# A change to a kernel

A Trainium2 kernel in raw Bass. Each change is traced through the code before it is run; then its result is given, and at the end why.

## The inputs

From the reference program:

~~~python
D_MODEL = 1024
BATCH = 1
SEQ = 256
DEPTH = 1
N_META = 16
CONV_CH = D_MODEL
CONV_WIDTH = 31
RET_HEADS = 4
RET_DK = 256
RET_DV = 512
RET_CHUNK = 128
ROPE_BASE = 10000.0
COLS_CONV = 2 * CONV_CH
COLS_Q = RET_HEADS * RET_DK
COLS_K = RET_HEADS * RET_DK
COLS_V = RET_HEADS * RET_DV
COLS_G = RET_HEADS * RET_DV
COLS_GATE = 2 * D_MODEL
PROJ_COLS = COLS_CONV + COLS_Q + COLS_K + COLS_V + COLS_G + COLS_GATE
N_EXPERTS = 32
TOP_K = 4
D_EXPERT = D_MODEL
SWIGLU_LIMIT = 7.0
SWIGLU_ALPHA = 1.702
EXPERT_BLOCK = 128
EPS = 1e-5
kernel_name = "hybrid_conv_retention_moe_block"
_drawn_inputs = setup_inputs
def setup_inputs(seed: int = 0) -> dict:
    key = jax.random.key(seed)
    ks = jax.random.split(key, 24)
    f32 = jnp.float32
    nrm = lambda k, shape, scale: jax.random.normal(k, shape, f32) * scale
    gain = lambda k, shape: 1.0 + 0.02 * jax.random.normal(k, shape, f32)
    return {
        "x": jax.random.normal(ks[0], (BATCH, SEQ, D_MODEL), f32),
        "meta_tokens": nrm(ks[1], (N_META, D_MODEL), 1.0),
        "norm_mix_w": gain(ks[2], (DEPTH, D_MODEL)),
        "w_in": nrm(ks[3], (DEPTH, D_MODEL, PROJ_COLS), D_MODEL ** -0.5),
        "conv_dw_w": nrm(ks[4], (DEPTH, CONV_WIDTH, CONV_CH), CONV_WIDTH ** -0.5),
        "conv_dw_b": nrm(ks[5], (DEPTH, CONV_CH), 0.02),
        "conv_ln_w": gain(ks[6], (DEPTH, CONV_CH)),
        "conv_ln_b": nrm(ks[7], (DEPTH, CONV_CH), 0.02),
        "w_conv_out": nrm(ks[8], (DEPTH, CONV_CH, D_MODEL), CONV_CH ** -0.5),
        "b_conv_out": nrm(ks[9], (DEPTH, D_MODEL), 0.02),
        "ret_gn_w": gain(ks[10], (DEPTH, RET_HEADS * RET_DV)),
        "w_ret_out": nrm(ks[11], (DEPTH, RET_HEADS * RET_DV, D_MODEL), (RET_HEADS * RET_DV) ** -0.5),
        "w_mix_out": nrm(ks[12], (DEPTH, D_MODEL, D_MODEL), D_MODEL ** -0.5),
        "norm_ffn_w": gain(ks[13], (DEPTH, D_MODEL)),
        "w_router": nrm(ks[14], (DEPTH, D_MODEL, N_EXPERTS), D_MODEL ** -0.5),
        "b_router": nrm(ks[15], (DEPTH, N_EXPERTS), 0.01),
        "w_gate_up": nrm(ks[16], (DEPTH, N_EXPERTS, D_MODEL, 2 * D_EXPERT), D_MODEL ** -0.5),
        "b_gate_up": nrm(ks[17], (DEPTH, N_EXPERTS, 2 * D_EXPERT), 0.02),
        "w_down": nrm(ks[18], (DEPTH, N_EXPERTS, D_EXPERT, D_MODEL), D_EXPERT ** -0.5),
        "b_down": nrm(ks[19], (DEPTH, N_EXPERTS, D_MODEL), 0.02),
        "norm_final_w": gain(ks[20], (D_MODEL,)),
    }
def setup_inputs(seed=0):
    import zlib
    import numpy as np
    out = dict(_drawn_inputs(seed))
    spreads = {}
    factors = {'b_gate_up': 5.497, 'b_down': 6.367, 'norm_final_w': 2.958}
    for name, (base, spread) in spreads.items():
        noise = np.random.default_rng([zlib.crc32(name.encode()), seed]).standard_normal(out[name].shape)
        drawn = base * np.exp(spread * noise) if base else spread * noise
        out[name] = __import__('jax').numpy.asarray(drawn.astype(out[name].dtype))
    for name, factor in factors.items():
        out[name] = (out[name] * factor).astype(out[name].dtype)
    return out
~~~

## The kernel

This version passes the check below. Parts that the changes do not touch are left out, as marked.

~~~python
from contextlib import ExitStack
import concourse.bass as bass
from concourse import mybir
F32 = mybir.dt.float32
I32 = mybir.dt.int32
U32 = mybir.dt.uint32
R32 = mybir.dt.float32r
BF16 = mybir.dt.bfloat16
ALU = mybir.AluOpType
ACT = mybir.ActivationFunctionType
AX_X = mybir.AxisListType.X
P = 128
D = 1024
KC = D // P
META = 16
REAL = 256
TT = REAL // P
TALL = META + REAL
TAPS = 31
PADL = TAPS - 1 - META
HEADS = 4
DK = 256
# ... lines 23 to 34 stand in the diff
EPS = 1e-5
LIMIT = 7.0
# ... lines 37 to 41 left out
        self.eng, self.sem, self.base, self.n = eng, sem, 0, 0
# ... lines 43 to 45 left out
    def wait(self, back=0):
# ... lines 47 to 53 left out
def build_block(nc, a, out):
    with ExitStack() as ctx:
        def sb(name, shape, dt=F32):
            return ctx.enter_context(nc.sbuf_tensor(name, shape, dt))
        def sem(name):
            return ctx.enter_context(nc.semaphore(name))
        pb = ctx.enter_context(nc.psum_tensor("pb", [P, 8, 512], F32))
        ring = sb("ring", [P, 6, KC, UNIT])
# ... lines 62 to 65 left out
        ubuf = sb("ubuf", [P, KC * (PADL + TALL)])
        scratch = sb("scratch", [P, 11268])
        whi = sb("whi", [P, HS, HW], R32)
        wlo = sb("wlo", [P, HS, HW], R32)
        bias3 = sb("bias3", [P, 3 * D], BF16)
        pick_e = sb("pick_e", [P, SLOTS], BF16)
        eid = sb("eid", [P, SLOTS])
        par = sb("par", [P, NPAR])
        ident = sb("ident", [P, P])
        ones = sb("ones", [P, P])
        before = sb("before", [P, P])
        iota_s = sb("iota_s", [P, SLOTS])
# ... lines 78 to 81 left out
        stat = sb("stat", [P, 24])
        wt = sb("wt", [P, 32, 2])
        topi = sb("topi", [P, TT, 8], U32)
        onehot = sb("onehot", [P, TT, SLOTS], BF16)
        table = sb("table", [1, MAXB + 1], I32)
        nblocks = sb("nblocks", [1, 2], I32)
# ... lines 88 to 90 left out
        upad = ubuf[:, :].rearrange("p (a b) -> p a b", a=KC)
        yret = ubuf[:, 0:KC * REAL].rearrange("p (a b) -> p a b", a=KC)
        pair_at = [0]
        def pair_of(rows, n):
            views = [parts[0:rows, pair_at[0] + c * n:pair_at[0] + (c + 1) * n] for c in range(2)]
# ... lines 96 to 107 stand in the diff
            n = 1
            for s in shape:
                n *= s
            v = flat[:, at[0]:at[0] + n]
# ... lines 112 to 137 left out
        junk1 = dflat[:, 5 * D + 384:6 * D + 384]
        sq = flat[:, 0:KC * REAL].rearrange("p (a b) -> p a b", a=KC)
        sga = rT[:, 0:KC, :]
        sgb = rT[:, KC:2 * KC, :]
        rflat = rT[:, :, :].rearrange("p a b -> p (a b)")
# ... lines 143 to 154 stand in the diff
        lg, mask, gdense, slot = (tmp(TT, NE) for _ in range(4))
        top, topf, gate4 = tmp(TT, 8), tmp(TT, TOPK), tmp(TT, TOPK)
        assert at[0] <= 4096
        xres = flat[:, 4096:4096 + TT * D].rearrange("p (a b) -> p a b", a=TT)
        x3 = flat[:, 8192:8192 + PARTS * TT * D // 2].bitcast(BF16).rearrange("p (q a b) -> p q a b", q=PARTS, a=TT)
# ... lines 160 to 167 left out
        e_in = [sem(f"e_in{s}") for s in range(6)]
# ... lines 169 to 188 left out
            sem(n) for n in ("yr_done", "sga_done", "sgb_done", "gb_done", "vm_done", "merged"))
# ... lines 190 to 223 stand in the diff
        RET = ((4, 5), (2, 5), (0, 9), (4, 6))
        GATES = ((2, 6), (0, 10), (4, 7), (2, 7))
        CONV = ((0, 11), (4, 8))
        MIX = ((2, 8), (4, 9))
# ... lines 228 to 235 stand in the diff
            def load(s, src, u):
                cols_ = slice(u * UNIT, u * UNIT + UNIT) if isinstance(u, int) else bass.ds(u * UNIT, UNIT)
                sp.dma_start(ring[:, s, :, :], src[:, :, cols_]).then_inc(landed[s], 16)
            xr = a["x"][0].rearrange("(t p) n -> p t n", p=P)
            sp.dma_start(hm[0:META, :], a["meta_tokens"]).then_inc(meta_in, 16)
            sp.dma_start(hx[:, 0, :], xr[:, 0, :]).then_inc(x_in, 16)
            sp.dma_start(wmb, a["norm_mix_w"][0:1, :].to_broadcast([P, D])).then_inc(wmb_in, 16)
            sp.dma_start(hx[:, 1, :], xr[:, 1, :]).then_inc(x_in, 16)
# ... lines 244 to 256 left out
            sp.wait_ge(m_lop, 16)
            load(1, w_in, U_G + 1)
            with sp.Fori(0, HEADS - 1) as h:
                sp.wait_ge(m_lop, 6 * h + 18)
                load(2, w_in, h + (U_Q + 1))
                sp.wait_ge(m_lop, 6 * h + 20)
                load(3, w_in, h + (U_K + 1))
                sp.wait_ge(m_lov, 6 * h + 2)
                load(4, w_in, 2 * h + (U_V + 2))
                sp.wait_ge(m_lov, 6 * h + 4)
                load(5, w_in, 2 * h + (U_V + 3))
                sp.wait_ge(m_lov, 6 * h + 6)
# ... lines 269 to 281 stand in the diff
                    load(slots + c, srcs[c], units[c])
# ... lines 283 to 292 left out
            pair(CONV[1][0], (w_co, w_co), (2, 3), 46, 44)
# ... lines 294 to 334 stand in the diff
                sp.dma_start(outr[:, t, :], osb[:, t, :]).then_inc(out_in, 16)
            sp.wait_ge(out_in, 16 * TT)
        @block.gpsimd
        def _(pool):
            pool.memset(ident[:, :], 0.0).then_inc(consts, 1)
            pool.memset(ones[:, :], 1.0).then_inc(consts, 1)
            pool.memset(before[:, :], 1.0).then_inc(consts, 1)
# ... lines 342 to 360 left out
            for t in range(3):
                rows = META if t == 2 else P
# ... lines 363 to 386 left out
            def head(h, last):
# ... lines 388 to 407 left out
                rsqrt(stat[:, 18:20], stat[:, 16:18], 2).then_inc(gp_done, 1)
# ... lines 409 to 414 left out
            rsqrt(stat[:, 18:20], stat[:, 16:18], TT).then_inc(lnp_done, 1)
            for g in range(UC):
                m_low(GATES[g][0] + 1, 1, 2 * (M_GATES + 2 * g) + 3)
            for t in range(TT):
                pool.wait_ge(vr_done, 4 + t)
# ... lines 420 to 440 stand in the diff
        @block.tensor
        def _(pe):
            def copyT(o, i, n):
                return pe.transpose(o, i, ident[0:n, 0:n])
# ... lines 445 to 580 left out
            for t in range(TT):
# ... lines 582 to 584 left out
                                    start=(k == 0), stop=(k == KC - 1))
# ... lines 586 to 595 stand in the diff
                    for n in range(PARTS * TT):
# ... lines 597 to 640 stand in the diff
            gather()
            pe.wait_ge(h2_done, 4)
            for t in range(TT):
                for c in range(2):
                    pe.matmul(pb[:, 2 * t + c, :], ident[:, :], hx[:, t, c * 512:(c + 1) * 512],
# ... lines 646 to 704 stand in the diff
            rows = {0: a["conv_dw_w"][0].rearrange("w (c p) -> (w c) p", p=P)}
            sc.dma_start(prow[:, 0, :], rows[0][0:P, :]).then_inc(par_in, 16)
            sc.dma_start(prow[0:TAPS * KC - P, 1, :], rows[0][P:TAPS * KC, :]).then_inc(par_in, 16)
# ... lines 708 to 711 left out
            for t in range(3):
# ... lines 713 to 719 left out
                sc.activation(junk1[0:rows_, :], hm[0:META, :] if t == 2 else hx[:, t, :], ACT.Square,
                              accum_out=stat[0:rows_, t:t + 1]).then_inc(sq_done, 1)
# ... lines 722 to 838 left out
            for t in range(TT):
                sc.wait_ge(xn_done, 4 + t)
                sc.activation(x3[:, 0, t, :], xn2[:, t, :], ACT.Copy).then_inc(x3_rdy, 1)
            for t in range(TT):
                sc.wait_ge(x2t, t + 1)
                sc.activation(xn2T[:, :, t * P:(t + 1) * P],
                              pb[:, 4 + 2 * t:6 + 2 * t, :].rearrange("p b (k n) -> p (b k) n", n=P),
                              ACT.Copy).then_inc(x2e, 1)
            sc.wait_ge(xr_rdy, 1)
            sc.activation(x3[:, 1, :, :], xres[:, :, :], ACT.Copy).then_inc(x3_rdy, 1)
            for t in range(TT):
                sc.wait_ge(shift_done, t + 1)
# ... lines 851 to 907 stand in the diff
                    sc.wait_ge(sq_done, 5 + t)
                sc.activation(junk2, pb[:, 2 * t:2 * t + 2, :].rearrange("p a b -> p (a b)"), ACT.Square,
                              accum_out=stat[:, t:t + 1]).then_inc(sq_done, 1)
        @block.vector
        def _(dve):
            def variance(t, rows, n):
                dve.wait_ge(sq_done, n)
                dve.tensor_scalar(stat[0:rows, 3 + t:4 + t], stat[0:rows, t:t + 1], 1.0 / D, EPS, ALU.mult,
                                  ALU.add).then_inc(vr_done, 1)
            dve.memset(bias3[3 * NE:P, :], 0.0).then_inc(zeroed, 1)
# ... lines 918 to 922 left out
            for t in range(3):
                rows = META if t == 2 else P
# ... lines 925 to 928 left out
            for t in range(3):
                dve.wait_ge(colse, t + 1)
                if t < 2:
                    src = pb[:, 4 + 2 * t:6 + 2 * t, :].rearrange("p b (k n) -> p (b k) n", n=P)
                    tok = slice(META + t * P, META + (t + 1) * P)
                else:
                    src = pb[:, 1, 0:KC * META].rearrange("p (k n) -> p k n", n=META)
# ... lines 936 to 1124 left out
            half = MAXB // 2
# ... lines 1126 to 1132 left out
            dve.memset(table[0:1, 0:1], 0).then_inc(table_done, 1)
            dve.tensor_copy(table[0:1, 1:MAXB + 1], tabf[0:1, :]).then_inc(table_done, 1)
            dve.tensor_scalar(nblocks[:, 1:2], pend[0:1, NE - 1:NE], -1.0, None, ALU.add).then_inc(table_done, 1)
            dve.tensor_copy(nblocks[:, 0:1], pend[0:1, NE - 1:NE]).then_inc(table_done, 1)
# ... lines 1137 to 1151 stand in the diff
                do(dve.tensor_scalar(gate4[:, t, :], gate4[:, t, :], stat[:, 12 + t:13 + t], None, ALU.mult))
                do(dve.tensor_tensor(hot4[:, t], hot4[:, t], gate4[:, t, :].rearrange("p (k o) -> p k o", o=1)
# ... lines 1154 to 1232 stand in the diff
                dve.wait_ge(pow_done, 6 + t)
                dve.scalar_tensor_tensor(out=osb[:, t, :], in0=pb[:, 2 * t:2 * t + 2, :].rearrange("p a b -> p (a b)"),
                                         scalar=stat[:, 6 + t:7 + t], in1=nwb[:, 1, :], op0=ALU.mult,
                                         op1=ALU.mult).then_inc(out_rdy, 1)
NAMES = ["x", "meta_tokens", "norm_mix_w", "w_in", "conv_dw_w", "conv_dw_b", "conv_ln_w", "conv_ln_b", "w_conv_out",
         "b_conv_out", "ret_gn_w", "w_ret_out", "w_mix_out", "norm_ffn_w", "w_router", "b_router", "w_gate_up",
         "b_gate_up", "w_down", "b_down", "norm_final_w"]
def shape_tables():
# ... lines 1241 to 1243 left out
    ang = (inv[:, None] * np.arange(TALL, dtype=f)[None, :]).astype(f)
    lg = np.log1p(-np.exp2(-5.0 - np.arange(HEADS)))
    n = np.arange(TALL)[None, :] - np.arange(P)[:, None]
    dec = np.where(n[:, None, :] >= 0, np.exp(lg[None, :, None] * np.maximum(n, 0)[:, None, :]), 0.0) * DK ** -0.5
# ... lines 1248 to 1253 stand in the diff
    from concourse.bass_utils import run_bass_kernel_spmd as run
# ... lines 1255 to 1261 stand in the diff
    out = nc.dram_tensor("out_0", (1, REAL, D), F32, kind="ExternalOutput").ap()
    build_block(nc, aps, out)
    return run(nc, [arrays], core_ids=[0]).results[0]["out_0"]
~~~

## The check

Each version is built for the chip and then run in the instruction-level simulator with its race detector on. The run must end, and the outputs must be finite and agree with the reference within bounds. A version can fail by a data race, a semaphore race, a deadlock, NaN or inf, wrong values, a read of memory that it has not written, or a refusal by the build. The simulator fills memory that was never written with NaN and refuses most reads of bytes that still belong to an earlier tile.

## Change 1, to the kernel above

~~~diff
--- before.py
+++ after.py
@@ -23,12 +23,12 @@
 DV = 512
 VC = DV // P
 UNIT = 256
+HID = 512
 NE = 32
 TOPK = 4
 SLOTS = 64
 MAXB = 48
-STEPS = D // UNIT
-HALVES = 6
+LOADS = 12
 HW = KC * UNIT // 2
 HS = 4
 PARTS = 3
@@ -96,12 +96,11 @@
             pair_at[0] += 2 * n
             return views
         nhi, nlo = (v.rearrange("p (k n) -> p k n", k=KC) for v in pair_of(P, KC * TALL))
-        pair_at[0] = 0
-        xhi, xlo = (v.rearrange("p (k n) -> p k n", k=KC) for v in pair_of(P, KC * SLOTS))
-        ahi, alo = (v.rearrange("p (k n) -> p k n", k=2) for v in pair_of(P, 2 * SLOTS))
-        yhi, ylo = pair_of(SLOTS, D)
-        gslot = stat[0:SLOTS, 21:22]
-        hotT = pair_of(SLOTS, REAL)[0]
+        gslot = stat[:, 21:22]
+        xT = ubuf[:, 0:512].rearrange("p (k n) -> p k n", k=KC)
+        actT = ubuf[:, 512:1024].rearrange("p (s c n) -> p s c n", s=2, c=4)
+        ysb = ubuf[:, 1024:1536]
+        hotT = ubuf[:, 1536:1536 + REAL]
         flat = scratch[:, :]
         at = [0]
         def tmp(*shape):
@@ -143,12 +142,12 @@
         lnd = flat[:, KC * REAL:(KC + 1) * REAL].rearrange("p (t n) -> p t n", t=TT)
         brows = rflat[0:3 * NE, 0:3 * D]
         gatehot = flat[:, 0:TT * SLOTS].rearrange("p (a b) -> p a b", a=TT)
-        hg = flat[0:SLOTS, 256:256 + UNIT]
-        hu = flat[0:SLOTS, 512:512 + UNIT]
-        sig = flat[0:SLOTS, 768:768 + UNIT]
-        act = flat[0:SLOTS, 1024:1024 + UNIT]
-        gates = flat[0:SLOTS, 1280:1280 + REAL]
+        hg = flat[0:SLOTS, 256:256 + HID]
+        hu = flat[0:SLOTS, 768:768 + HID]
+        sig = flat[0:SLOTS, 1280:1280 + HID]
+        gates = flat[:, 1792:1792 + REAL]
         pick = flat[:, 2048:3072]
+        act = pick[0:SLOTS, :].rearrange("p (s n) -> p s n", s=2)
         at[0] = 3072
         wr = tmp(KC, NE)
         brb, nblk, pend = tmp(NE), tmp(NE), tmp(NE)
@@ -190,34 +189,26 @@
         h2_done, x2t, x2e, lgt, route = sem("h2_done"), sem("x2t"), sem("x2e"), sem("lgt"), sem("route")
         shift_done, wt_done, route_step = sem("shift_done"), sem("wt_done"), sem("route_step")
         exp_done, rank_done, table_done = sem("exp_done"), sem("rank_done"), sem("table_done")
+        rank_step = sem("rank_step")
         w_used = sem("w_used")
-        hi_done = sem("hi_done")
-        lo_v, lo_p = sem("lo_v"), sem("lo_p")
         lgt_read = sem("lgt_read")
+        hid_done = sem("hid_done")
         min_rdy, clip_rdy, sig_rdy, prod_rdy, act_rdy = (
             sem(n) for n in ("min_rdy", "clip_rdy", "sig_rdy", "prod_rdy", "act_rdy"))
-        turned, ahi_rdy, alo_rdy = sem("turned"), sem("ahi_rdy"), sem("alo_rdy")
-        yhi_rdy, ylo_rdy, ght_done, gslot_rdy, hotT_rdy = (
-            sem(n) for n in ("yhi_rdy", "ylo_rdy", "ght_done", "gslot_rdy", "hotT_rdy"))
-        hot_rdy, gathered, xhi_rdy, xlo_rdy = sem("hot_rdy"), sem("gathered"), sem("xhi_rdy"), sem("xlo_rdy")
-        gh_rdy, sel_rdy, slot_step = sem("gh_rdy"), sem("sel_rdy"), sem("slot_step")
+        turned, at_rdy = sem("turned"), sem("at_rdy")
+        down_done, y_rdy, scat_done = sem("down_done"), sem("y_rdy"), sem("scat_done")
+        ght_done, gslot_rdy, hotT_rdy = sem("ght_done"), sem("gslot_rdy"), sem("hotT_rdy")
+        hot_rdy, gathered, xt_rdy = sem("hot_rdy"), sem("gathered"), sem("xt_rdy")
+        gh_rdy, sel_rdy, sel_used, slot_step = sem("gh_rdy"), sem("sel_rdy"), sem("sel_used"), sem("slot_step")
         zeroed, x3_rdy, xr_rdy, b3_step = sem("zeroed"), sem("x3_rdy"), sem("xr_rdy"), sem("b3_step")
         acc_done, fin, out_rdy, out_in = sem("acc_done"), sem("fin"), sem("out_rdy"), sem("out_in")
         w_in = a["w_in"][0].rearrange("(k p) n -> p k n", p=P)
         w_co = a["w_conv_out"][0].rearrange("(k p) n -> p k n", p=P)
         w_ro = a["w_ret_out"][0].rearrange("(k p) n -> p k n", p=P)
         w_mo = a["w_mix_out"][0].rearrange("(k p) n -> p k n", p=P)
-        w_gu = a["w_gate_up"][0]
-        w_dn = a["w_down"][0]
-        LAST = slice(0, HW // 2)
-        def gate_src(e, q, up):
-            c0 = (D if up else 0) + q * UNIT
-            return w_gu[bass.ds(e, 1), :, c0:c0 + UNIT].rearrange("o (k p) n -> p (o k) n", p=P)
-        def down_src(e, q):
-            return w_dn[bass.ds(e, 1), q * UNIT:(q + 1) * UNIT, :].rearrange("o (k p) n -> p (o k) n", p=P)
-        def lo_count(b, k):
-            q, h = divmod(k, HALVES)
-            return 20 * b + (5 * q + h + 1) if h < 4 else 8 * b + (2 * q + h - 3)
+        w_gu, w_dn = a["w_gate_up"], a["w_down"]
+        def expert_src(e, of, i):
+            return of[bass.ds(e, 1), i, :, :].rearrange("o p n -> p (o n)")
         UC = D // UNIT
         U_A, U_B = 0, UC
         U_Q, U_K, U_V, U_G, U_GA, U_GB = 2 * UC, 3 * UC, 4 * UC, 6 * UC, 8 * UC, 9 * UC
@@ -228,8 +219,8 @@
         M_HEADS, M_GATES = 2 * UC, 2 * UC + 6 * HEADS
         def m_raw(s, c):
             return ring[:, s, :, :].rearrange("p a b -> p (a b)")[:, c * HW:(c + 1) * HW]
-        def raw_half(k):
-            return ring[:, k // 2 % 6, :, :].rearrange("p a b -> p (a b)")[:, k % 2 * HW:(k % 2 + 1) * HW]
+        def unit_at(n):
+            return ring[:, n % 6, :, :].rearrange("p a b -> p (a b)").rearrange("p (k n) -> p k n", k=2)
         block = ctx.enter_context(nc.Block())
         @block.sync
         def _(sp):
@@ -269,13 +260,8 @@
                 load(0, w_in, 2 * h + (U_G + 2))
                 sp.wait_ge(m_lop, 6 * h + 22)
                 load(1, w_in, 2 * h + (U_G + 3))
-            def unit(e_prev, e, j):
-                q, kind = divmod(j, 3)
-                dst = ring[:, j % 6, :, :]
-                if kind == 2:
-                    dst = dst.rearrange("p a b -> p (a b)").rearrange("p (a b) -> p a b", a=2)
-                src = gate_src(e, q, kind) if kind < 2 else down_src(e if q else e_prev, q - 1 if q else STEPS - 1)
-                sp.dma_start(dst, src).then_inc(e_in[j % 6], 16)
+            def unit(n, e, of, i):
+                sp.dma_start(ring[:, n % 6, :, :].rearrange("p a b -> p (a b)"), expert_src(e, of, i)).then_inc(e_in[n % 6], 16)
             def pair(slots, srcs, units, full_a, full_b):
                 for c in range(2):
                     sp.wait_ge(a_full if c == 0 or not full_b else b_full, full_b if c and full_b else full_a)
@@ -294,41 +280,44 @@
             pair(MIX[0][0], (w_mo, w_mo), (0, 1), 48, 46)
             sp.wait_ge(a_full, 50)
             sp.wait_ge(b_full, 48)
-            unit(0, 0, 0)
-            unit(0, 0, 1)
+            unit(0, 0, w_gu, 0)
+            unit(1, 0, w_gu, 1)
             pair(MIX[1][0], (w_mo, w_mo), (2, 3), 52, 50)
             sp.dma_start(wr, a["w_router"][0].rearrange("(k p) n -> p k n", p=P)).then_inc(rout_in, 16)
             sp.dma_start(brb, a["b_router"][0:1, :].to_broadcast([P, NE])).then_inc(rout_in, 16)
             sp.dma_start(nwb[:, 0, :], a["norm_ffn_w"][0:1, :].to_broadcast([P, D])).then_inc(nwb_in, 16)
             sp.dma_start(nwb[:, 1, :], a["norm_final_w"].rearrange("(o n) -> o n", o=1)[0:1, :]
                          .to_broadcast([P, D])).then_inc(nwb_in, 16)
-            def slot_free(b, j):
-                k = 2 * (j - 6) + 1
-                if j % 3 == 2:
-                    sp.wait_ge(w_used, 24 * b + (HS + k + 1))
-                else:
-                    sp.wait_ge(lo_v, lo_count(b, k))
             sp.wait_ge(a_full, 54)
-            unit(0, 0, 2)
-            unit(0, 0, 3)
+            unit(2, 0, w_gu, 2)
+            unit(3, 0, w_gu, 3)
             sp.wait_ge(b_full, 52)
-            unit(0, 0, 4)
-            unit(0, 0, 5)
+            unit(4, 0, w_gu, 4)
+            unit(5, 0, w_gu, 5)
             sp.wait_ge(table_done, 4)
             nb = sp.value_load(nblocks[0:1, 0:1], min_val=NE, max_val=MAXB - 1)
             before_last = sp.value_load(nblocks[0:1, 1:2], min_val=NE - 1, max_val=MAXB - 2)
+            def reload(b, i, e, of, j):
+                sp.wait_ge(w_used, LOADS * b + (i - 1))
+                unit(4 + i, e, of, j)
             with sp.Fori(0, before_last) as b:
                 e0 = sp.value_load(table[0:1, bass.ds(b + 1, 1)], min_val=0, max_val=NE - 1)
                 e1 = sp.value_load(table[0:1, bass.ds(b + 2, 1)], min_val=0, max_val=NE - 1)
-                for j in range(6, 18):
-                    slot_free(b, j)
-                    unit(e0, e0 if j < 12 else e1, j % 12)
+                for i in (2, 3):
+                    reload(b, i, e0, w_gu, 4 + i)
+                for i in (4, 5):
+                    reload(b, i, e0, w_dn, i - 4)
+                for i in (6, 7, 8, 9):
+                    reload(b, i, e1, w_gu, i - 6)
+                for i in (10, 11):
+                    reload(b, i, e0, w_dn, i - 8)
+                for i in (12, 13):
+                    reload(b, i, e1, w_gu, i - 8)
             el = sp.value_load(table[0:1, bass.ds(nb, 1)], min_val=0, max_val=NE - 1)
-            for j in range(6, 12):
-                slot_free(before_last, j)
-                unit(el, el, j)
-            slot_free(before_last, 14)
-            unit(el, el, 2)
+            for i in (2, 3):
+                reload(before_last, i, el, w_gu, 4 + i)
+            for i in (4, 5, 6, 7):
+                reload(before_last, i, el, w_dn, i - 4)
             outr = out[0].rearrange("(t p) n -> p t n", p=P)
             for t in range(TT):
                 sp.wait_ge(out_rdy, t + 1)
@@ -420,21 +409,6 @@
                 rsqrt(stat[:, 6 + t:7 + t], stat[:, 3 + t:4 + t], 1).then_inc(pow_done, 1)
             pool.wait_ge(x3_rdy, TT + 1)
             pool.tensor_tensor(xres[:, :, :], xres[:, :, :], x3[:, 1, :, :], ALU.subtract).then_inc(xr_rdy, 1)
-            pool.wait_ge(table_done, 4)
-            nb = pool.value_load(nblocks[0:1, 0:1], min_val=NE, max_val=MAXB - 1)
-            def low(b, k):
-                cols_ = slice(HW // 2, HW) if k % HALVES == 5 else slice(0, HW)
-                pool.wait_ge(hi_done, 24 * b + (k + 1))
-                pool.tensor_tensor(wlo[:, k % HS, cols_], raw_half(k)[:, cols_], whi[:, k % HS, cols_].bitcast(F32),
-                                   ALU.subtract).then_inc(lo_p, 1)
-            with pool.Fori(0, nb) as b:
-                for k in range(STEPS * HALVES):
-                    if k % HALVES > 3:
-                        low(b, k)
-            for c, cols_ in enumerate((slice(0, HW), slice(HW // 2, HW))):
-                pool.wait_ge(hi_done, 24 * nb + (c + 1))
-                pool.tensor_tensor(wlo[:, c, cols_], raw_half(4 + c)[:, cols_], whi[:, c, cols_].bitcast(F32),
-                                   ALU.subtract).then_inc(lo_p, 1)
             for t in range(TT):
                 pool.wait_ge(vr_done, 6 + t)
                 rsqrt(stat[:, 6 + t:7 + t], stat[:, 3 + t:4 + t], 1).then_inc(pow_done, 1)
@@ -586,10 +560,10 @@
                 ins.then_inc(lgt, 1)
             pe.wait_ge(route, 2)
             pe.wait_ge(lgt_read, 2)
-            pe.matmul(pb[:, 6, 0:NE], before[:, :], mask[:, 0, :], start=True, stop=True).then_inc(w_used, 1)
-            pe.matmul(pb[:, 6, NE:2 * NE], before[:, :], mask[:, 1, :], start=True, stop=False).then_inc(w_used, 1)
-            pe.matmul(pb[:, 6, NE:2 * NE], ones[:, :], mask[:, 0, :], start=False, stop=True).then_inc(w_used, 1)
-            pe.matmul(pb[:, 6, 2 * NE:3 * NE], ones[:, :], mask[:, 0, :], start=True, stop=False).then_inc(w_used, 1)
+            pe.matmul(pb[:, 6, 0:NE], before[:, :], mask[:, 0, :], start=True, stop=True).then_inc(rank_step, 1)
+            pe.matmul(pb[:, 6, NE:2 * NE], before[:, :], mask[:, 1, :], start=True, stop=False).then_inc(rank_step, 1)
+            pe.matmul(pb[:, 6, NE:2 * NE], ones[:, :], mask[:, 0, :], start=False, stop=True).then_inc(rank_step, 1)
+            pe.matmul(pb[:, 6, 2 * NE:3 * NE], ones[:, :], mask[:, 0, :], start=True, stop=False).then_inc(rank_step, 1)
             pe.matmul(pb[:, 6, 2 * NE:3 * NE], ones[:, :], mask[:, 1, :], start=False, stop=True).then_inc(rank_done, 1)
             def gather():
                 for k in range(KC):
@@ -597,44 +571,64 @@
                         ins = pe.matmul(pb[:, 7, k * SLOTS:(k + 1) * SLOTS], x3[:, n % PARTS, n // PARTS, k * P:(k + 1) * P],
                                         onehot[:, n // PARTS, :], start=(n == 0), stop=(n == PARTS * TT - 1))
                 ins.then_inc(gathered, 1)
-            def split_product(pairs, stop):
-                ins = None
-                for m, (x, y) in enumerate(((0, 0), (0, 1), (1, 0))):
-                    for o, st, mv in pairs:
-                        ins = pe.matmul(o, st[x], mv[y], start=False, stop=(stop and m == 2), skip_group_check=True)
+            def loaded(n, turn):
+                pe.wait_ge(e_in[n % 6], 32 * turn + 16 * (1 + n // 6))
+            def hidden(s, n0, turn, n=None):
+                bank = 4 + s
+                if n is not None:
+                    pe.wait_ge(min_rdy, n)
+                    pe.wait_ge(clip_rdy, n)
+                for u in range(2):
+                    pe.matmul(pb[u * SLOTS:(u + 1) * SLOTS, bank, :], pick_e[:, :],
+                              bias3[:, u * D + s * HID:u * D + (s + 1) * HID],
+                              start=True, stop=False, skip_group_check=True)
+                for i in range(4):
+                    loaded(n0 + i, turn)
+                    w = unit_at(n0 + i)
+                    for k in range(2):
+                        for u in range(2):
+                            ins = pe.matmul(pb[u * SLOTS:(u + 1) * SLOTS, bank, :], xT[:, 2 * i + k, :],
+                                            w[:, k, u * HID:(u + 1) * HID], start=False,
+                                            stop=(i == 3 and k == 1), skip_group_check=True)
+                    ins.then_inc(w_used, 1)
+            def turn_act(s, n):
+                pe.wait_ge(act_rdy, n)
+                for c in range(4):
+                    o, i = pb[:, 7, c * SLOTS:(c + 1) * SLOTS], act[:, s, c * P:(c + 1) * P]
+                    if c:
+                        ins = pe.transpose(o, i, ident[0:SLOTS, 0:SLOTS])
+                    else:
+                        pe.matmul(o, i, ident[0:SLOTS, 0:SLOTS], start=True, stop=True)
+                ins.then_inc(turned, 1)
+            def down(s, n0, turn):
+                for i in range(2):
+                    loaded(n0 + i, turn)
+                    w = unit_at(n0 + i)
+                    for k in range(2):
+                        for c in range(2):
+                            ins = pe.matmul(pb[c * SLOTS:(c + 1) * SLOTS, 6, :], actT[:, s, 2 * i + k, :],
+                                            w[:, k, c * HID:(c + 1) * HID], start=False,
+                                            stop=(s == 1 and i == 1 and k == 1), skip_group_check=True)
+                    ins.then_inc(w_used, 1)
                 return ins
-            def low_ready(b, k):
-                pe.wait_ge(lo_v if k % HALVES < 4 else lo_p, lo_count(b, k))
-            def hidden(b, k, stop):
-                up = k % HALVES // 2
-                low_ready(b, k)
-                for r in range(KC // 2):
-                    c = k % 2 * (KC // 2) + r
-                    mv = [w[:, k % HS, r * UNIT:(r + 1) * UNIT] for w in (whi, wlo)]
-                    ins = split_product([(pb[0:SLOTS, 4, up * UNIT:(up + 1) * UNIT], (xhi[:, c, :], xlo[:, c, :]), mv)],
-                                        stop and r == KC // 2 - 1)
-                ins.then_inc(w_used, 1)
-            def down(k, stop):
-                st = (ahi[:, k % 2, :], alo[:, k % 2, :])
-                split_product([(pb[0:SLOTS, 5 + c, :], st, [w[:, k % HS, c * 512:(c + 1) * 512] for w in (whi, wlo)])
-                               for c in range(2)], stop).then_inc(w_used, 1)
-            def turn_act(n):
-                pe.wait_ge(act_rdy, n + 1)
+            def down_bias():
                 for c in range(2):
-                    ins = pe.matmul(pb[:, 7, c * SLOTS:(c + 1) * SLOTS], act[:, c * P:(c + 1) * P],
-                                    ident[0:SLOTS, 0:SLOTS], start=True, stop=True)
-                ins.then_inc(turned, 1)
+                    ins = pe.matmul(pb[c * SLOTS:(c + 1) * SLOTS, 6, :], pick_e[:, :],
+                                    bias3[:, 2 * D + c * HID:2 * D + (c + 1) * HID],
+                                    start=True, stop=False, skip_group_check=True)
+                ins.then_inc(sel_used, 1)
             def turn_gates():
                 for t in range(TT):
-                    ins = pe.matmul(pb[0:SLOTS, 7, t * P:(t + 1) * P], gatehot[:, t, :], ident[:, :],
-                                    start=True, stop=True)
+                    for c in range(2):
+                        ins = pe.matmul(pb[c * SLOTS:(c + 1) * SLOTS, 7, t * P:(t + 1) * P], gatehot[:, t, :], ident[:, :],
+                                        start=True, stop=True, skip_group_check=True)
                 ins.then_inc(ght_done, 1)
             def scatter(stop):
                 for t in range(TT):
-                    for n in range(4):
-                        c, part = n // 2, (yhi, ylo)[n % 2]
-                        ins = pe.matmul(pb[:, 2 * t + c, :], hotT[:, t * P:(t + 1) * P], part[:, c * 512:(c + 1) * 512],
-                                        start=False, stop=stop and n % 2 == 1, skip_group_check=True)
+                    for c in range(2):
+                        rows = slice(c * SLOTS, (c + 1) * SLOTS)
+                        ins = pe.matmul(pb[:, 2 * t + c, :], hotT[rows, t * P:(t + 1) * P], ysb[rows, :],
+                                        start=False, stop=stop, skip_group_check=True)
                 return ins
             pe.wait_ge(x3_rdy, TT + PARTS - 1)
             pe.wait_ge(hot_rdy, 2)
@@ -646,59 +640,41 @@
                               start=True, stop=False, skip_group_check=True)
             pe.wait_ge(b3_step, 6)
             pe.wait_ge(zeroed, 1)
-            pe.wait_ge(gh_rdy, 1)
-            pe.wait_ge(xlo_rdy, 1)
-            turn_gates()
             pe.wait_ge(table_done, 4)
-            nb = pe.value_load(nblocks[0:1, 0:1], min_val=NE, max_val=MAXB - 1)
-            with pe.Fori(0, nb) as b:
-                for q in range(STEPS):
-                    k = q * HALVES
-                    if q == 0:
-                        pe.wait_ge(xlo_rdy, b + 1)
-                        pe.wait_ge(sel_rdy, b + 1)
-                    pe.wait_ge(clip_rdy, 4 * b + (q + 1))
-                    pe.matmul(pb[0:SLOTS, 4, :], pick_e[:, :],
-                              bias3[:, 0:2 * D].rearrange("p (u n) -> p u n", u=2)[:, :, q * UNIT:(q + 1) * UNIT],
-                              start=True, stop=False, skip_group_check=True)
-                    hidden(b, k, False)
-                    hidden(b, k + 1, True)
-                    if q == 0:
-                        pe.wait_ge(hotT_rdy, b + 1)
-                    turn_act(4 * b + (q + 1))
-                    hidden(b, k + 2, False)
-                    hidden(b, k + 3, True)
-                    if q == 3:
-                        pe.wait_ge(hot_rdy, 2 * b + 4)
-                        pe.wait_ge(alo_rdy, 4 * b + (q + 1))
-                        gather()
-                        pe.wait_ge(hotT_rdy, b + 1)
-                        pe.wait_ge(ylo_rdy, b + 1)
-                        scatter(False)
-                    pe.wait_ge(alo_rdy, 4 * b + (q + 1))
-                    if q == 1:
-                        pe.wait_ge(ylo_rdy, b + 1)
-                        for c in range(2):
-                            pe.matmul(pb[0:SLOTS, 5 + c, :], pick_e[:, :], bias3[:, 2 * D + c * 512:2 * D + (c + 1) * 512],
-                                      start=True, stop=False, skip_group_check=True)
-                    low_ready(b, k + 4)
-                    down(k + 4, False)
-                    pe.wait_ge(lo_v, 20 * b + (5 * q + 5))
-                    low_ready(b, k + 5)
-                    down(k + 5, q == 0)
-                    if q == 3:
-                        pe.wait_ge(gh_rdy, 2 * b + 3)
-                        pe.wait_ge(xlo_rdy, b + 2)
-                        turn_gates()
-            pe.wait_ge(hotT_rdy, nb + 1)
-            turn_act(4 * nb + 1)
-            pe.wait_ge(alo_rdy, 4 * nb + 1)
-            pe.wait_ge(lo_p, 8 * nb + 1)
-            down(4, False)
-            pe.wait_ge(lo_v, 20 * nb + 1)
-            pe.wait_ge(lo_p, 8 * nb + 2)
-            down(5, True)
-            pe.wait_ge(ylo_rdy, nb + 1)
+            last = pe.value_load(nblocks[0:1, 1:2], min_val=NE - 1, max_val=MAXB - 2)
+            pe.wait_ge(xt_rdy, 1)
+            pe.wait_ge(sel_rdy, 1)
+            hidden(0, 0, 0)
+            def first_half(b, more):
+                hidden(1, 4, b, 2 * b + 1)
+                if more:
+                    pe.wait_ge(hot_rdy, 2 * b + 4)
+                    gather()
+                pe.wait_ge(hotT_rdy, b + 1)
+                pe.wait_ge(y_rdy, b + 1)
+                scatter(False).then_inc(scat_done, 1)
+                if more:
+                    pe.wait_ge(xt_rdy, b + 2)
+                turn_act(0, 2 * b + 1)
+                down_bias()
+                pe.wait_ge(at_rdy, 2 * b + 1)
+                down(0, 8, b)
+                pe.wait_ge(gh_rdy, 2 * b + 2)
+                turn_gates()
+            def second_half(b, n0):
+                pe.wait_ge(gslot_rdy, b + 1)
+                turn_act(1, 2 * b + 2)
+                pe.wait_ge(at_rdy, 2 * b + 2)
+                down(1, n0, b)
+            with pe.Fori(0, last) as b:
+                first_half(b, True)
+                pe.wait_ge(sel_rdy, b + 2)
+                hidden(0, 10, b, 2 * b + 2)
+                second_half(b, 14)
+            first_half(last, False)
+            second_half(last, 10)
+            pe.wait_ge(hotT_rdy, last + 2)
+            pe.wait_ge(y_rdy, last + 2)
             scatter(True).then_inc(acc_done, 1)
         @block.scalar
         def _(sc):
@@ -851,57 +827,38 @@
                 sc.activation(gate4[:, t, :], gate4[:, t, :], ACT.Exp, accum_out=stat[:, 10 + t:11 + t]).then_inc(exp_done, 1)
             sc.wait_ge(xr_rdy, 2)
             sc.activation(x3[:, 2, :, :], xres[:, :, :], ACT.Copy).then_inc(x3_rdy, 1)
-            def tokens(n):
-                sc.wait_ge(gathered, n)
-                sc.activation(xhi[:, :, :], pb[:, 7, :].rearrange("p (k n) -> p k n", n=SLOTS), ACT.Copy).then_inc(xhi_rdy, 1)
-            tokens(1)
             sc.wait_ge(table_done, 4)
-            nb = sc.value_load(nblocks[0:1, 0:1], min_val=NE, max_val=MAXB - 1)
-            def high(b, k):
-                if k % 2 == 0:
-                    sc.wait_ge(e_in[k // 2 % 6], 32 * b + 16 * (1 + k // 12))
-                sc.wait_ge(w_used, 24 * b + (k + 1))
-                sc.activation(whi[:, k % HS, :], raw_half(k), ACT.Copy).then_inc(hi_done, 1)
+            last = sc.value_load(nblocks[0:1, 1:2], min_val=NE - 1, max_val=MAXB - 2)
             def sigmoid(n):
-                sc.wait_ge(min_rdy, n)
+                sc.wait_ge(min_rdy, n + 1)
                 sc.activation(sig, hg, ACT.Sigmoid, scale=ALPHA).then_inc(sig_rdy, 1)
-            def act_high(n):
+            def act_turned(s, n):
                 sc.wait_ge(turned, n)
-                sc.activation(ahi[:, :, :], pb[:, 7, 0:2 * SLOTS].rearrange("p (k n) -> p k n", n=SLOTS),
-                              ACT.Copy).then_inc(ahi_rdy, 1)
-            def slot_gates(n):
-                sc.wait_ge(ght_done, n)
-                sc.activation(gates, pb[0:SLOTS, 7, 0:REAL], ACT.Copy, accum_out=gslot).then_inc(gslot_rdy, 1)
-            def out_high(b):
-                sc.wait_ge(w_used, 24 * b + (HS + 6))
-                sc.activation(yhi[:, :], pb[0:SLOTS, 5:7, :].rearrange("p a b -> p (a b)"), ACT.Copy, scale=gslot).then_inc(yhi_rdy, 1)
-            with sc.Fori(0, nb) as b:
+                sc.activation(actT[:, s, :, :], pb[:, 7, 0:4 * SLOTS].rearrange("p (c n) -> p c n", n=SLOTS),
+                              ACT.Copy).then_inc(at_rdy, 1)
+            def slot_gates(b):
+                sc.wait_ge(ght_done, b + 1)
+                sc.wait_ge(hotT_rdy, b + 1)
+                sc.activation(gates, pb[:, 7, 0:REAL], ACT.Copy, accum_out=gslot).then_inc(gslot_rdy, 1)
+            def weigh(b, used):
+                sc.wait_ge(w_used, used)
+                sc.wait_ge(scat_done, b + 1)
+                sc.wait_ge(gslot_rdy, b + 1)
+                sc.activation(ysb, pb[:, 6, :], ACT.Copy, scale=gslot).then_inc(y_rdy, 1)
+            sigmoid(1)
+            with sc.Fori(0, last) as b:
                 sc.activation(stat[:, 20:21], mhalf[:, :], ACT.Sigmoid)
-                for q in range(STEPS):
-                    k = q * HALVES
-                    high(b, k)
-                    sigmoid(4 * b + (q + 1))
-                    high(b, k + 1)
-                    if q == 0:
-                        slot_gates(b + 1)
-                    high(b, k + 2)
-                    if q == 1:
-                        out_high(b)
-                    high(b, k + 3)
-                    high(b, k + 4)
-                    act_high(4 * b + (q + 1))
-                    high(b, k + 5)
-                    if q == 3:
-                        tokens(b + 2)
-            sigmoid(4 * nb + 1)
-            slot_gates(nb + 1)
-            act_high(4 * nb + 1)
-            sc.wait_ge(e_in[2], 32 * nb + 16)
-            for k in (4, 5):
-                sc.wait_ge(w_used, 24 * nb + (k - 3))
-                sc.activation(whi[:, k % HS, :], raw_half(k), ACT.Copy).then_inc(hi_done, 1)
-            sc.wait_ge(w_used, 24 * nb + (HS + 2))
-            sc.activation(yhi[:, :], pb[0:SLOTS, 5:7, :].rearrange("p a b -> p (a b)"), ACT.Copy, scale=gslot).then_inc(yhi_rdy, 1)
+                sigmoid(2 * b + 2)
+                act_turned(0, 2 * b + 1)
+                slot_gates(b)
+                act_turned(1, 2 * b + 2)
+                sigmoid(2 * b + 3)
+                weigh(b, LOADS * b + 16)
+            sigmoid(2 * last + 2)
+            act_turned(0, 2 * last + 1)
+            slot_gates(last)
+            act_turned(1, 2 * last + 2)
+            weigh(last, LOADS * last + 12)
             sc.wait_ge(acc_done, 1)
             for t in range(TT):
                 if t:
@@ -1137,15 +1094,17 @@
             def pick_rows(b):
                 col = tabf[:, b:b + 1] if isinstance(b, int) else tabf[:, bass.ds(b, 1)]
                 dve.tensor_scalar(pick_e[:, :], eid[:, :], col, None, ALU.is_equal).then_inc(sel_rdy, 1)
-            def tokens_low(n):
-                dve.wait_ge(xhi_rdy, n)
-                dve.tensor_tensor(xlo[:, :, :], pb[:, 7, :].rearrange("p (k n) -> p k n", n=SLOTS),
-                                  xhi[:, :, :].bitcast(F32), ALU.subtract).then_inc(xlo_rdy, 1)
-            dve.memset(gatehot[:, :, :], 0.0).then_inc(gh_rdy, 1)
-            dve.memset(act, 0.0).then_inc(act_rdy, 1)
+            def tokens(n):
+                dve.wait_ge(gathered, n)
+                dve.tensor_copy(xT, pb[:, 7, :].rearrange("p (k n) -> p k n", n=SLOTS)).then_inc(xt_rdy, 1)
             dve.wait_ge(eid_in, 16)
             pick_rows(0)
-            tokens_low(1)
+            dve.wait_ge(gathered, 1)
+            dve.memset(hg, 0.0).then_inc(min_rdy, 1)
+            dve.memset(hu, 0.0).then_inc(clip_rdy, 1)
+            tokens(1)
+            dve.memset(ysb, 0.0).then_inc(y_rdy, 1)
+            dve.memset(hotT, 0.0).then_inc(hotT_rdy, 1)
             for t in range(TT):
                 dve.wait_ge(exp_done, t + 1)
                 do(dve.reciprocal(stat[:, 12 + t:13 + t], stat[:, 10 + t:11 + t]))
@@ -1154,79 +1113,52 @@
                                      .to_broadcast([P, TOPK, NE]), ALU.mult))
                 do(dve.tensor_reduce(gdense[:, t, :], hot4[:, t].rearrange("p k e -> p e k"), AX_X, ALU.add))
             dve.wait_ge(table_done, 4)
-            nb = dve.value_load(nblocks[0:1, 0:1], min_val=NE, max_val=MAXB - 1)
-            def low(b, k):
-                dve.wait_ge(hi_done, 24 * b + (k + 1))
-                dve.tensor_tensor(wlo[:, k % HS, :], raw_half(k), whi[:, k % HS, :].bitcast(F32),
-                                  ALU.subtract).then_inc(lo_v, 1)
-            def last_low(b, k):
-                dve.wait_ge(hi_done, 24 * b + (k + 1))
-                dve.tensor_tensor(wlo[:, k % HS, LAST], raw_half(k)[:, LAST], whi[:, k % HS, LAST].bitcast(F32),
-                                  ALU.subtract).then_inc(lo_v, 1)
-            def activate(n, used, half=None):
+            last = dve.value_load(nblocks[0:1, 1:2], min_val=NE - 1, max_val=MAXB - 2)
+            def gate_rows(n, e):
+                for t in range(TT):
+                    dve.tensor_scalar(gatehot[:, t, :], iota_s[:, :], slot[:, t, e:e + 1] if isinstance(e, int) else slot[:, t, bass.ds(e, 1)],
+                                      gdense[:, t, e:e + 1] if isinstance(e, int) else gdense[:, t, bass.ds(e, 1)],
+                                      ALU.is_equal, ALU.mult).then_inc(gh_rdy, 1)
+                dve.wait_ge(gh_rdy, 2 * n + 2)
+            def next_rows(n, e):
+                dve.wait_ge(hot_rdy, 2 * n)
+                dve.tensor_scalar(iota_s[:, :], iota_s[:, :], float(SLOTS), None, ALU.add).then_inc(slot_step, 1)
+                dve.wait_ge(slot_step, n)
+                for t in range(TT):
+                    dve.tensor_scalar(onehot[:, t, :], iota_s[:, :], slot[:, t, bass.ds(e, 1)], None,
+                                      ALU.is_equal).then_inc(hot_rdy, 1)
+            def activate(s, n, used):
                 dve.wait_ge(w_used, used)
-                dve.wait_ge(act_rdy, n)
-                dve.tensor_scalar(hg, pb[0:SLOTS, 4, 0:UNIT], LIMIT, None, ALU.min).then_inc(min_rdy, 1)
-                dve.tensor_scalar(hu, pb[0:SLOTS, 4, UNIT:2 * UNIT], -LIMIT, LIMIT, ALU.max, ALU.min).then_inc(clip_rdy, 1)
-                if half:
-                    low(*half)
-                    low(half[0], half[1] + 1)
+                if not isinstance(n, int):
+                    dve.wait_ge(act_rdy, n - 1)
+                dve.tensor_scalar(hg, pb[0:SLOTS, 4 + s, :], LIMIT, None, ALU.min).then_inc(min_rdy, 1)
+                dve.tensor_scalar(hu, pb[SLOTS:P, 4 + s, :], -LIMIT, LIMIT, ALU.max, ALU.min).then_inc(clip_rdy, 1)
                 dve.wait_ge(sig_rdy, n)
                 dve.tensor_tensor(sig, sig, hg, ALU.mult).then_inc(prod_rdy, 1)
-                dve.wait_ge(clip_rdy, n)
+                dve.wait_ge(clip_rdy, n + 1)
                 dve.wait_ge(prod_rdy, n)
-                dve.scalar_tensor_tensor(out=act, in0=hu, scalar=1.0, in1=sig, op0=ALU.add,
+                dve.scalar_tensor_tensor(out=act[:, s, :], in0=hu, scalar=1.0, in1=sig, op0=ALU.add,
                                          op1=ALU.mult).then_inc(act_rdy, 1)
-            def slots_hot(n):
-                dve.wait_ge(gslot_rdy, n)
-                dve.tensor_scalar(hotT[:, :], pb[0:SLOTS, 7, 0:REAL], 0.0, None, ALU.is_gt).then_inc(hotT_rdy, 1)
-            def act_low(n):
-                dve.wait_ge(ahi_rdy, n)
-                dve.tensor_tensor(alo[:, :, :], pb[:, 7, 0:2 * SLOTS].rearrange("p (k n) -> p k n", n=SLOTS),
-                                  ahi[:, :, :].bitcast(F32), ALU.subtract).then_inc(alo_rdy, 1)
-            def out_low(n):
-                dve.wait_ge(yhi_rdy, n)
-                dve.scalar_tensor_tensor(out=ylo[:, :], in0=pb[0:SLOTS, 5:7, :].rearrange("p a b -> p (a b)"), scalar=gslot,
-                                         in1=yhi[:, :].bitcast(F32), op0=ALU.mult, op1=ALU.subtract).then_inc(ylo_rdy, 1)
-            with dve.Fori(0, nb) as b:
-                e = dve.value_load(table[0:1, bass.ds(b + 1, 1)], min_val=0, max_val=NE - 1)
+            def slots_hot(b):
+                dve.wait_ge(gslot_rdy, b + 1)
+                dve.tensor_scalar(hotT, gates, 0.0, None, ALU.is_gt).then_inc(hotT_rdy, 1)
+            gate_rows(0, 0)
+            second = dve.value_load(table[0:1, 2:3], min_val=0, max_val=NE - 1)
+            next_rows(1, second)
+            activate(0, 1, 4)
+            with dve.Fori(0, last) as b:
                 e1 = dve.value_load(table[0:1, bass.ds(b + 2, 1)], min_val=0, max_val=NE - 1)
-                for q in range(STEPS):
-                    k = q * HALVES
-                    activate(4 * b + (q + 1), 24 * b + (HS + k - 2), (b, k))
-                    if q == 0:
-                        slots_hot(b + 1)
-                    low(b, k + 2)
-                    low(b, k + 3)
-                    if q == 1:
-                        out_low(b + 1)
-                    act_low(4 * b + (q + 1))
-                    last_low(b, k + 5)
-                    if q == 1:
-                        dve.wait_ge(ght_done, b + 1)
-                        dve.wait_ge(gh_rdy, 2 * b + 1)
-                        for t in range(TT):
-                            dve.tensor_scalar(gatehot[:, t, :], iota_s[:, :], slot[:, t, bass.ds(e, 1)],
-                                              gdense[:, t, bass.ds(e, 1)], ALU.is_equal, ALU.mult).then_inc(gh_rdy, 1)
-                        dve.wait_ge(gh_rdy, 2 * b + 3)
-                        dve.wait_ge(hot_rdy, 2 * b + 2)
-                        dve.tensor_scalar(iota_s[:, :], iota_s[:, :], float(SLOTS), None, ALU.add).then_inc(slot_step, 1)
-                        dve.wait_ge(slot_step, b + 1)
-                        dve.wait_ge(gathered, b + 1)
-                        for t in range(TT):
-                            dve.tensor_scalar(onehot[:, t, :], iota_s[:, :], slot[:, t, bass.ds(e1, 1)], None,
-                                              ALU.is_equal).then_inc(hot_rdy, 1)
-                    if q == 3:
-                        dve.wait_ge(w_used, 24 * b + (HS + 19))
-                        pick_rows(b + 1)
-                        tokens_low(b + 2)
-            activate(4 * nb + 1, 24 * nb + (HS - 2))
-            slots_hot(nb + 1)
-            act_low(4 * nb + 1)
-            dve.wait_ge(hi_done, 24 * nb + 2)
-            dve.tensor_tensor(wlo[:, 1, LAST], raw_half(5)[:, LAST], whi[:, 1, LAST].bitcast(F32),
-                              ALU.subtract).then_inc(lo_v, 1)
-            out_low(nb + 1)
+                e2 = dve.value_load(table[0:1, bass.ds(b + 3, 1)], min_val=0, max_val=NE - 1)
+                activate(1, 2 * b + 2, LOADS * b + 8)
+                tokens(b + 2)
+                dve.wait_ge(sel_used, b + 1)
+                pick_rows(b + 1)
+                slots_hot(b)
+                gate_rows(b + 1, e1)
+                next_rows(b + 2, e2)
+                activate(0, 2 * b + 3, LOADS * b + 14)
+            activate(1, 2 * last + 2, LOADS * last + 8)
+            slots_hot(last)
             for t in range(TT):
                 variance(t, P, 6 + t)
             for t in range(TT):
@@ -1248,6 +1180,10 @@
     rows = np.arange(P)
     eid = np.where(rows < 3 * NE, rows % NE, -1).astype(f)[:, None].repeat(SLOTS, 1)
     return {"eid": np.ascontiguousarray(eid), "cos": np.cos(ang).astype(f), "sin": np.sin(ang).astype(f), "decay": np.ascontiguousarray(dec.astype(f))}
+def expert_units(w_gate_up, w_down):
+    gu = w_gate_up[0].reshape(NE, 4, 2, P, 2, 2, HID).transpose(0, 5, 1, 3, 2, 4, 6).reshape(NE, 8, P, 2 * D)
+    dn = w_down[0].reshape(NE, 4, 2, P, D).transpose(0, 1, 3, 2, 4).reshape(NE, 4, P, 2 * D)
+    return {"w_gate_up": gu, "w_down": dn}
 def kernel(**inputs):
     import numpy as np
     import concourse.bacc as bacc
@@ -1255,7 +1191,8 @@
     nc = bacc.Bacc("TRN2", target_bir_lowering=False, num_devices=1)
     arrays, aps = {}, {}
     tables = shape_tables()
-    for name in NAMES + list(tables):
+    tables.update(expert_units(np.asarray(inputs["w_gate_up"]), np.asarray(inputs["w_down"])))
+    for name in dict.fromkeys(NAMES + list(tables)):
         arr = np.ascontiguousarray(tables[name] if name in tables else inputs[name])
         arrays[f"in_{name}"] = arr
         aps[name] = nc.dram_tensor(f"in_{name}", arr.shape, mybir.dt.from_np(arr.dtype), kind="ExternalInput").ap()
~~~

### Trace

1. Hunks, in order.
- Constants: `HID = 512`, `LOADS = 12`; `STEPS` and `HALVES` go.
- Views: `xT`, `actT`, `ysb`, `hotT` move to `ubuf` as F32; `gslot` gets 128 rows.
- `flat`: `hg` 256:768, `hu` 768:1280, `sig` 1280:1792, `gates` 1792:2048, `act` over `pick` (2048:3072).
- Semaphores: `rank_step`, `sel_used`, `at_rdy`, `y_rdy`, `scat_done`, `xt_rdy` are new.
- Sync: whole-unit loads from host-reordered weights, `reload` gated on `w_used`.
- Pool: the low-part loop is removed.
- PE: fp32 products, two column halves, banks 4/5 hidden, 6 down, 7 shared.
- ACT and DVE: new loops.
- Host: `expert_units`.

2. Host layout. `w_gate_up[0]` becomes (NE,4,2,P,2,2,HID), rows (i,k,p), columns (u,s,h). `transpose(0, 5, 1, 3, 2, 4, 6)` gives (e,s,i,p,k,u,h), so unit 4s+i holds (k,u,h) per row. `hidden` multiplies `xT[:, 2 * i + k, :]` with `w[:, k, u * HID:...]`: rows 256i+128k+p, which matches. For down, unit 2s+i pairs with `actT[:, s, 2 * i + k, :]`, row 512s+256i+128k+p. Biases use `u * D + s * HID` and `2 * D + c * HID`. The layouts agree. `dict.fromkeys` declares each name once.

3. Ring and loads. Is a slot overwritten early, or a count shifted by the old four rank increments? Those now go to `rank_step`. Consumption in a turn is units 0-3, 4-7, 8-9, 10-13, 14-15, and unit 16 is unit 4 of the next turn. `reload` of i=2 writes n=6 into slot 0 after `w_used` ≥ 12b+1, when unit 0 is finished. i=13 writes n=17, slot 5, after 12b+12, when unit 11 is finished. `loaded(16, 0)` would be 48 and `loaded(4, 1)` is 32+16=48. Sources: n=6,7 are e0's gate units 6,7; 8,9 down 0,1; 10-13 e1's 0-3; 14,15 e0's down 2,3; 16,17 e1's 4,5. The tail n=6..11 gives gate 6,7 and down 0-3. Every slot is reread only after its full 16.

4. `w_used` waits: prologue 4; `hidden(1)` to 12b+8; `down(0)` 12b+10; `hidden(0)` 12b+14; `down(1)` 12b+16. DVE waits 4, 12b+8, 12b+14; ACT waits 12b+16, and 12·last+12 on the short tail. They agree, and only PE increments it.

5. Run b=0 for deadlock. Memsets give `min_rdy`, `clip_rdy`, `y_rdy`, `hotT_rdy` = 1. `activate(0,1,4)` raises `min_rdy` to 2; ACT's `sigmoid(1)` waits for 2; `act_rdy` becomes 1. PE's `hidden(1,4,0,1)` passes. `hot_rdy` ≥ 4 comes from `next_rows(1)`. The scatter passes on the zeros. PE then needs `xt_rdy` 2: DVE does `activate(1,2,8)`, whose `sig_rdy` 2 comes from ACT's `sigmoid(2)`, ahead of `act_turned`. Then `tokens(2)` runs. `turn_act(0,1)`, `down_bias`, `at_rdy` 1, `down(0)`, `gh_rdy` 2, `turn_gates` follow. DVE's `sel_used` 1 frees `pick_rows(1)`; PE's `sel_rdy` 2 passes. `gslot_rdy` 1 needs only `ght_done` 1 and `hotT_rdy` 1. No cycle.

6. A middle trip, b=5: `y_rdy` ≥ 6 comes from `weigh(4)` after `w_used` 64, reached by `down(1)` of trip 4. `hot_rdy` ≥ 14 comes from `next_rows(6)` (2, then two per call: 14). `hotT_rdy` ≥ 6 comes from `slots_hot(4)`. At the end `hotT_rdy` and `y_rdy` reach last+2 through `slots_hot(last)` and `weigh(last)`.

7. PSUM. Bank 4: `hidden(0,10,b,2b+2)` waits for the reads of `activate(0,2b+1)`. Bank 5: n=2b+1 covers `activate(1,2b)`. Bank 6: `y_rdy` b+1 precedes `down_bias`, so `weigh(b-1)` is done. Bank 7: gather, `xt_rdy`, turn, `at_rdy`, gates, `gslot_rdy`, turn, `at_rdy`; each reader is waited for before the next writer.

8. Do two `start=True` groups in one bank erase each other? The Trainium skill on PSUM says the clear covers the bank across the quadrants written; u=0 writes partitions 0-63 and u=1 writes 64-127, hence separate quadrants. In `turn_gates`, t=1 clears t=0's bits but leaves its data. Two unordered writes from different row tiles of one tiling mode into one bank and quadrant would be hazardous: `scatter` sends rows 0-63 to bank 2t and rows 64-127 to 2t+1, so the halves never share a bank. The output starts, 0 and 64, are legal column tiles by the Trainium skill on TensorE. Operands are plain F32 on both sides; the bias is bf16 on both sides.

9. SBUF reuse. `tokens(b+2)` overwrites `xT` after `gathered`, issued behind `hidden(1)`; the Trainium skill on TensorE says matmuls complete in program order. `hotT` is rewritten after `gslot_rdy`, behind the scatter. `ysb` waits for `scat_done` b+1. `gates` waits for `hotT_rdy`; `gatehot` follows `gslot_rdy`; `onehot` follows `gathered`; `pick_e` waits for `sel_used`. `act[:, s]` is rewritten after a `w_used` count issued behind its turn. `sig` is rewritten only after `min_rdy`, issued after `act_rdy` n-1.

10. Does `activate(0, 1, 4)`, which skips the `act_rdy` wait, collide with the memset of `hg`? It is a same-engine overwrite; DVE then waits for its own later `gh_rdy` 2 and `slot_step` 1, on a strict FIFO, so the memset is complete.

11. Block bookkeeping. `gate_rows(0, 0)` runs with `iota_s` unshifted; `next_rows(1, second)` uses table[2], block 1. In the loop `gate_rows(b+1, table[b+2])` sees a shift of 64(b+1), and `next_rows(b+2, table[b+3])` shifts again. With last ≤ 46, b+3 ≤ 48, inside 49 columns. Scatter of block b-1 uses `hotT` and `ysb` of b-1. `gslot` is a row sum over tokens, repeated in both halves by `turn_gates`.

12. Operands. `hu` reads PSUM partitions 64-127 into 0-63; one tensor input, and the final `scalar_tensor_tensor` has `hu` and `sig` both starting at 0. `ubuf` has 2288 columns against 1792 used. The earlier `yret` readers precede `gathered`, which DVE awaits first. Homes of `hot4` and `tabf` are left out; whether the earlier `hg` memset or the wider views touch them cannot be settled from printed lines.

13. No printed line shows a fault. The riskiest new access is PE's reuse of bank 7 by four products per trip, closed by `pe.wait_ge(xt_rdy, b + 2)`, the two `at_rdy` waits and `gslot_rdy`. The forecast is a pass, with the unseen `flat` views as remaining doubt.

Verdict before the run: it passes the check (chance of passing: 79 in 100).

### Result

The version passed the check. It also gave the right result on a Trainium2 chip.

## Why change 1 passed

A near version failed with a data race:

~~~text
RaceCondition: Single-core race (core 0)
WRITE(scratch) without proper synchronization with prior op READ(scratch) which is DVE instruction #480, but this WRITE is only synchronized with DVE instructions through #479.
Prior Instruction I-4831 : DVE TensorScalarPtr wait:S[prod_rdy]>=1 out=[dt.float32@scratch_set+2048:[[11268, 64], [1, 512]]] in=[dt.float32@scratch_set+768:[[11268, 64], [1, 512]], 1, dt.float32@scratch_set+1280:[[11268, 64], [1, 512]]] op0=AluOpType.add reverse0=False op1=AluOpType.mult reverse1=False apply_transpose=False is_tensor_scalar_addr=False is_scalar_tensor_tensor=True is_tensor_tensor_scan=False negate_second_output=False  update:S[act_rdy]++1
[cut]
~~~

From that version to this one:

~~~diff
--- before.py
+++ after.py
@@ -595,6 +595,9 @@
                 pe.wait_ge(act_rdy, n)
                 for c in range(4):
-                    ins = pe.transpose(pb[:, 7, c * SLOTS:(c + 1) * SLOTS], act[:, s, c * P:(c + 1) * P],
-                                       ident[0:SLOTS, 0:SLOTS])
+                    o, i = pb[:, 7, c * SLOTS:(c + 1) * SLOTS], act[:, s, c * P:(c + 1) * P]
+                    if c:
+                        ins = pe.transpose(o, i, ident[0:SLOTS, 0:SLOTS])
+                    else:
+                        pe.matmul(o, i, ident[0:SLOTS, 0:SLOTS], start=True, stop=True)
                 ins.then_inc(turned, 1)
             def down(s, n0, turn):
@@ -1127,4 +1130,6 @@
             def activate(s, n, used):
                 dve.wait_ge(w_used, used)
+                if not isinstance(n, int):
+                    dve.wait_ge(act_rdy, n - 1)
                 dve.tensor_scalar(hg, pb[0:SLOTS, 4 + s, :], LIMIT, None, ALU.min).then_inc(min_rdy, 1)
                 dve.tensor_scalar(hu, pb[SLOTS:P, 4 + s, :], -LIMIT, LIMIT, ALU.max, ALU.min).then_inc(clip_rdy, 1)
~~~

The change removes the old prologue's `dve.memset(act, 0.0).then_inc(act_rdy, 1)` and moves the wait that it primed one count lower, from `act_rdy` n to n-1, skipped by the first call. It keeps one-buffered `hg`, `hu` and `sig` under two activations per block. In the first trip `hidden(1, ...)` needs only the memset increments of `min_rdy` and `clip_rdy`, so `w_used` reaching 8 proves nothing about the preceding activation. What orders it is `if not isinstance(n, int):` / `dve.wait_ge(act_rdy, n - 1)`: at n=2, `act_rdy` must be 1 before `hg` and `hu` are rewritten. The first call, n=1, has no predecessor, so it may skip.

The near version lacked those two lines. Its message names the read as the `act_rdy` instruction with `wait:S[prod_rdy]>=1`, output at scratch 2048 (`act`, s=0) and inputs at 768 (`hu`) and 1280 (`sig`): `activate(0, 1, 4)`. The write is not named in the printed part, but the clip into `hu` of `activate(1, 2, ...)` fits: DVE's last wait on its own work before it is `prod_rdy` 1, raised by the product just ahead of #480. ACT's sigmoid into `sig` fits less well, since it waits for `min_rdy` 3, which DVE raises after #480. Rule, from the message: issue behind instruction #480 does not count as waiting for its read; the known order ended at #479. The other differing hunk, in `turn_act`, does not touch these bytes.

The trace in hindsight. The forecast was right. One wording is loose: step 3 counts units 0-3 in a turn, but they are consumed once, before the loop, and a full turn takes the twelve units 4-15, as the counts of step 4 have it. Step 9 came nearest to the deciding line: "`sig` is rewritten only after `min_rdy`, issued after `act_rdy` n-1". It covered `sig` but not `hg` or `hu`, which the same wait guards, and step 13 put the greatest risk in bank 7 instead. Recounts hold: for b=5, `y_rdy` 6, `hot_rdy` 14, `w_used` 64; `ubuf` 2288 columns against 1792; table index at most 48 of 49 columns. Step 10 rests on the order of later same-engine increments, and the passing run accepts it. Step 12 left open `hot4`, `tabf` and the wider `flat` views; the pass in the simulator and the right chip result settle that doubt for these inputs.

To carry over. When a change makes single scratch buffers serve successive activations and drops a primed wait, check for each buffer, not one only, that a counted wait or an explicit drain that covers the last reader precedes the next write, including the first trip.
